# Latent attention followed by grouped ALiBi attention, with gates and output projections

A Trainium2 kernel in raw Bass, and a series of changes to it. Each change is traced through the code, then its result is given.

SP streams weights into the four-slot ring `raw`; ACT copies each slot to a high part in `w[0]`, DVE subtracts to get the low part in `w[1]`, and PE projects into the two halves of `acc`. After 17 input steps and two gate steps come eight latent-attention pairs, seven of eight steps and a last one of six, and the attention units of one pair run as four stages spread over the steps that follow it. An output projection of 32 steps follows, then eight band-attention pairs of 40 steps and a second output projection. Projected rows are squared by ACT into `rows`, summed and scaled by DVE, and turned for use as keys in `kT` and queries in `qT`. Each engine runs its own instruction stream, and semaphores with running counts order every hand-over.

## The inputs

The reference program's inputs, by name, type and shape:

~~~text
x: float32 [1, 256, 2048]
a_ln: float32 [1, 2048]
a_w_in: float32 [1, 2048, 3136]
a_ln_q: float32 [1, 512]
a_w_q_up: float32 [1, 512, 3072]
a_ln_kv: float32 [1, 512]
a_w_kv_up: float32 [1, 512, 4096]
a_q_norm: float32 [1, 192]
a_k_norm: float32 [1, 192]
a_w_o: float32 [1, 2048, 2048]
kv_ln: float32 [2048]
kv_w: float32 [2048, 12288]
kv_k_norm: float32 [3, 128]
b_ln: float32 [1, 2048]
b_w_in: float32 [1, 2048, 8192]
b_q_norm: float32 [1, 3, 128]
b_w_o: float32 [1, 2048, 2048]
~~~

## The kernel

This version passes the check below. Parts that the changes do not touch are left out, as marked.

~~~python
from contextlib import ExitStack
import numpy as np
import concourse.bass as bass
from concourse import mybir
F32 = mybir.dt.float32
F32R = mybir.dt.float32r
ALU = mybir.AluOpType
ACT = mybir.ActivationFunctionType
AX_X = mybir.AxisListType.X
P = 128
HP = P // 2
SEQ = 256
D = 2048
KC = D // P
TILES = SEQ // P
HEADS = 16
PAIRS = HEADS // 2
LORA = 512
LC = LORA // P
ROPE = 64
HALF = ROPE // 2
QK = P + ROPE
GROUPS = 3
EPS = 1e-6
NEG = -1e30
RING = 4
WARM = 3
STEP = 2 * 512
SET_UPS = 2 + 2
MLA_STEPS = 8
Q_STEP = 2 * 384
B_STEPS = 40
OUT_STEPS = 32
IN_STEPS = 2 * 8 + 1
FIRST_GATES = 2
MLA_0 = IN_STEPS + FIRST_GATES
LAST_STEPS = MLA_STEPS - FIRST_GATES
OUT_A_0 = MLA_0 + MLA_STEPS * (PAIRS - 1) + LAST_STEPS
GATE_FILLS = PAIRS // 2
KEYS_QUERIES, GATES = range(2)
B_0 = OUT_A_0 + OUT_STEPS
OUT_B_0 = B_0 + B_STEPS * PAIRS
LAST = OUT_B_0 + OUT_STEPS
B_QUARTERS = B_STEPS // 2
# ... lines 45 to 48 left out
OUT_FILLS = 4
OUT_ORDER = [(j, q) for j in (0, 1) for q in range(7)] + [(0, 7), (1, 7)] + [(j, q) for j in (2, 3) for q in range(8)]
OUT_FILL_END = [max(k for k, (j, _) in enumerate(OUT_ORDER) if j == fill) for fill in range(OUT_FILLS)]
Q01, K01, K2V0, V12, Q2GATE = range(5)
B_CHAINS = [(Q01, 3, 4), (K01, 7, 4), (K2V0, 11, 2), (Q2GATE, 19, 2)]
B_BLOCKS = [(Q01, 0, 6, 4), (K01, 1, 10, 2), (K2V0, 2, 14, 4)]
MLA_CHAIN_0 = 2
B_CHAIN_0 = MLA_CHAIN_0 + 2 * PAIRS
HALF_FILLS = 2 * OUT_FILLS
H_SQUARES_AT = (16, 18, 25)
H_TURNED_AT = (17, 19, 20, 22, 26, 28)
UNITS = 4
B_UNIT_0 = UNITS * PAIRS
B_ROUND_0 = 4 + 6 * PAIRS
def mla_round(i, k):
    return i * 6 - 1 + k
def mla_keys_of(u):
    return (u % TILES + 1) * P
def mla_prob_round(i, u):
    return mla_round(i, (1 if isinstance(i, int) and i == PAIRS else 2) + u)
def mla_units(i, s, later):
    return [(i - back, back % 2, stage, s + 8 * (back - 1) - 3 - stage)
            for back in (2, 1) if back <= later
            for stage in (3, 2, 1, 0) if 0 <= s + 8 * (back - 1) - 3 - stage < UNITS]
def b_round(i, k):
    return i * UNITS + (B_ROUND_0 - UNITS) + k
QUAD = P // 4
def b_units(s):
    return [(stage, s - 2 - stage) for stage in (3, 2, 1, 0) if 0 <= s - 2 - stage < UNITS]
def after_pairs(k):
    return (PAIRS - 1, 1, LAST_STEPS + k) if k < FIRST_GATES else (PAIRS, 0, k - FIRST_GATES)
B_LAST_SLOTS = [0, 1, 3, 5, 7, 9, 11, 12, 13]
def token_order():
    return np.arange(SEQ).reshape(HP, 2, TILES).transpose(2, 1, 0).reshape(-1)
GAIN_COLS = {}
_at = 0
for _n, _w in (("a_ln", KC), ("kv_ln", KC), ("b_ln", KC), ("ln_q", LC), ("ln_kv", LC), ("q_nope", 1), ("k_nope", 1),
# ... lines 86 to 88 left out
N_GAINS = _at
CONST_COLS = {}
# ... lines 91 to 96 left out
N_MLA_CONSTS = CONST_COLS["sin"][1]
BAND = SEQ + P
N_PHASE = 2 * TILES * BAND
assert _at <= N_PHASE
def build_program(nc, xT, x_later, x_tok, identity, consts, alibis, gains, w_in, w_pe, w_kv, w_gate_first, w_gate, w_q, w_out_a, w_b, w_out_b, out_tok):
    ctx = ExitStack()
    with ctx:
        def sb(name, shape, dt=F32):
            return ctx.enter_context(nc.sbuf_tensor(name, shape, dt))
        def sem(name):
            return ctx.enter_context(nc.semaphore(name))
        def split_pair(name, shape):
            return sb(name + "_hi", shape, F32R), sb(name + "_lo", shape, F32R)
# ... lines 110 to 124 left out
        v = sb("v", [P, TILES * 6 * P])
        gate = sb("gate", [P, 2, TILES, 2 * P])
        rows = sb("rows", [P, 2, TILES, 512])
        prob = sb("prob", [P, 2, 512])
        probT = sb("probT", [P, 512])
        q_ropes = (qT[:, 2 * 512:3 * 512], v[:, 2 * 512:3 * 512])
        og = sb("og", [P, 2, P])
        out = sb("out", [P, 2, P])
        half = sb("half", [P, 1])
        mhalf = sb("mhalf", [P, 8])
        ss = sb("ss", [P, 2, 8])
        ms = sb("ms", [P, 8])
        rms = sb("rms", [P, 8])
        x_ms = sb("x_ms", [P, TILES])
        x_eps = sb("x_eps", [P, TILES])
        tok_ss = sb("tok_ss", [P, 2 * TILES])
        h_ss = sb("h_ss", [P, TILES, OUT_FILLS])
        tok_sum = sb("tok_sum", [P, TILES])
        r = sb("r", [P, TILES])
# ... lines 144 to 148 left out
        acc = ctx.enter_context(nc.psum_tensor("acc", [P, 2, TILES, 512], F32))
        score = ctx.enter_context(nc.psum_tensor("score", [P, 512], F32))
        turn = ctx.enter_context(nc.psum_tensor("turn", [P, 512], F32))
        pv_bank = ctx.enter_context(nc.psum_tensor("pv_bank", [P, 512], F32))
        og_bank = ctx.enter_context(nc.psum_tensor("og_bank", [P, 512], F32))
# ... lines 154 to 156 left out
        def cst(name):
            a, b = CONST_COLS[name]
            return phase[:, a:b]
        def gn(name):
            a, b = GAIN_COLS[name]
            return gain[:, a:b]
# ... lines 163 to 169 left out
        def later_order(head_columns, tile):
            return head_columns.rearrange("p a (t h x j) -> p (a t) h x j", t=TILES, h=2, x=TILES)[:, :, :, tile]
# ... lines 172 to 179 left out
        def x_chunk(c):
            return x_parts[c // 4][:, (c % 4) * SEQ:(c % 4 + 1) * SEQ]
# ... lines 182 to 221 left out
        squares = sem("squares")
        sums = sem("sums")
        means = sem("means")
        rms_ready = sem("rms_ready")
        rows_ready = sem("rows_ready")
        turn_full = sem("turn_full")
        turn_read = sem("turn_read")
        blocked = sem("blocked")
        gained = sem("gained")
        rot_step = sem("rot_step")
        pe_T_ready = sem("pe_T_ready")
        pe_turned = sem("pe_turned")
        pe_ready = sem("pe_ready")
        pe_sums = sem("pe_sums")
        pe_rotated = sem("pe_rotated")
        pe_squares = sem("pe_squares")
        v_act = sem("v_act")
        v_dve = sem("v_dve")
        tables = sem("tables")
# ... lines 241 to 263 left out
        def _(sp):
            def load_x(m):
                sp.dma_start(x_two(m), xT[:, 2 * m:2 * m + 2]).then_inc(x_loaded[m], 16)
            def load(n, static_n, src, width):
                s = static_n % RING
                if static_n >= RING:
                    sp.wait_ge(lo_ready, step_count(n, static_n) - (RING - 1))
                sp.dma_start(raw[:, s, 0:width], src).then_inc(raw_full[s], 16)
            load_x(0)
            sp.dma_start(gain[:], gains).then_inc(gains_loaded, 16)
            load_x(1)
            for n in range(1, 2 * 8):
# ... lines 276 to 286 left out
            for m in range(2 * TILES):
                sp.wait_ge(tok_squares, m + 1)
                sp.dma_start(tok_parts[m], x_later[m]).then_inc(res_loaded, 16)
            def mla_pair(i, steps):
                for s in range(steps):
                    if s < 2:
                        load((i, MLA_STEPS), MLA_0 + s, w_kv[i, s], STEP)
                    elif s in (4, 5):
                        load((i, MLA_STEPS), MLA_0 + s, w_q[i, s - 4], Q_STEP)
                    else:
                        load((i, MLA_STEPS), MLA_0 + s, w_gate[i, s - 2 if s < 4 else s - 4], STEP)
# ... lines 298 to 339 left out
            def b_pair(i, attend):
                for s in range(B_QUARTERS):
                    if not attend and s == 2:
                        stream_rms(1)
                    for k, (_, at, units) in enumerate(B_CHAINS):
                        if s == at:
                            chain(i * 4 + (B_CHAIN_0 + k), units * TILES)
                    if attend and s == 13:
                        halve(i - 1)
# ... lines 349 to 356 left out
        def _(act):
# ... lines 358 to 373 left out
            def stream_squares(j):
# ... lines 375 to 378 left out
                last.then_inc(x_squares, 1)
            def stream_highs(dst, ln, m):
                act.wait_ge(h_turned, m + 1)
                for c in range(2):
# ... lines 383 to 385 left out
            def half_r(g):
                act.wait_ge(r_ready, g + 1)
                nc.scalar.activation(r_half[:], r[:], ACT.Copy, scale=0.5).then_inc(r_half_ready, 1)
            def chain_squares(c, buf, steps, pair, width):
                act.wait_ge(slot_used, steps)
                nc.scalar.activation(rows[:, buf, :, 0:width], acc[:, pair, :, 0:width], ACT.Square)\
                    .then_inc(squares, 1)
            def turned(rnd, dst, width, g=None):
                act.wait_ge(turn_full, rnd + 1)
                if g is None:
                    last = nc.scalar.activation(dst, turn[:, 0:width], ACT.Copy)
# ... lines 397 to 406 left out
            def unit_exp(U, u, width):
                act.wait_ge(top_ready, U + 1)
                nc.scalar.activation(prob[:, u % 2, 0:width], prob[:, u % 2, 0:width], ACT.Exp,
                                     bias=top_neg[:, u:u + 1], accum_out=den[:, u:u + 1])\
                    .then_inc(prob_ready, 1)
            def unit_turned(rnd, u, width):
                turned(rnd, probT[:, 0:width], width)
            def unit_store(U, i, u):
# ... lines 415 to 425 left out
            act.wait_ge(set_up, SET_UPS)
            nc.scalar.activation(half[:], half[:], ACT.Copy).then_inc(tables_loaded, 1)
            act.wait_ge(gains_loaded, 16)
            act.wait_ge(x_loaded[0], 16)
            nc.scalar.activation(xa[0][:, 0], x_chunk(0), ACT.Copy, scale=gn("a_ln")[:, 0:1]).then_inc(first_x_hi, 1)
            act.wait_ge(first_full, 16)
            nc.scalar.activation(w[0][:, 0, 0:STEP // 2], raw[:, 0, 0:STEP // 2], ACT.Copy).then_inc(first_hi, 1)
            nc.scalar.activation(xa[0][:, 1], x_chunk(1), ACT.Copy, scale=gn("a_ln")[:, 1:2]).then_inc(x_split, 1)
            act.wait_ge(raw_full[0], 16)
            nc.scalar.activation(w[0][:, 0, STEP // 2:STEP], raw[:, 0, STEP // 2:STEP], ACT.Copy).then_inc(hi_ready, 1)
            act.wait_ge(x_loaded[1], 16)
            nc.scalar.activation(xa[0][:, 2], x_chunk(2), ACT.Copy, scale=gn("a_ln")[:, 2:3]).then_inc(first_x_hi, 1)
            act.wait_ge(raw_full[1], 16)
            nc.scalar.activation(w[0][:, 1, 0:STEP // 2], raw[:, 1, 0:STEP // 2], ACT.Copy).then_inc(first_hi, 1)
            nc.scalar.activation(xa[0][:, 3], x_chunk(3), ACT.Copy, scale=gn("a_ln")[:, 3:4]).then_inc(x_split, 1)
            nc.scalar.activation(w[0][:, 1, STEP // 2:STEP], raw[:, 1, STEP // 2:STEP], ACT.Copy).then_inc(hi_ready, 1)
            for n in range(2, 4):
                x_highs(n)
                highs(n, n, count=1)
            for n in range(MLA_0):
# ... lines 446 to 457 left out
                if n == 16:
                    act.wait_ge(slot_used, IN_STEPS)
                    nc.scalar.activation(pe_T, acc[0:ROPE, 0, 0, 0:SEQ], ACT.Copy).then_inc(pe_T_ready, 1)
                if n == MLA_0 - 1:
                    latent_highs(1, 0)
# ... lines 463 to 472 left out
                highs(n + 4, n + 4, KC * ROPE if n + 4 == 16 else STEP, count=1)
            def gate_tanhs(steps, par, pair, col=0):
                act.wait_ge(slot_used, steps)
                for t in range(TILES):
                    last = nc.scalar.activation(gate[:, par, t], acc[:, pair, t, col:col + 2 * P], ACT.Tanh,
                                                scale=r_half[:, t:t + 1])
                last.then_inc(gate_tanh, 1)
            def mla_gate_tanhs(i):
                act.wait_ge(slot_used, i * MLA_STEPS + (MLA_0 + 4))
                for t in range(TILES):
                    last = nc.scalar.activation(gate[:, :, t], acc[:, GATES, t].rearrange("p (r d) -> p r d", r=2),
                                                ACT.Tanh, scale=r_half[:, t:t + 1])
                last.then_inc(gate_tanh, 1)
            def mla_keys(i, par):
                pair = KEYS_QUERIES
                chain_squares(i * 2 + MLA_CHAIN_0, MLA_CHAIN_0 % 2, i * MLA_STEPS + (MLA_0 + 2), pair, 2 * P)
                nc.scalar.activation(v[:, par * 512:par * 512 + 512].rearrange("p (t d) -> p t d", t=TILES),
                                     acc[:, pair, :, 2 * P:4 * P], ACT.Copy).then_inc(v_act, 1)
            def mla_keys_turned(par, rnd):
                base = par * 768
                act.wait_ge(turn_full, rnd + 1)
                nc.scalar.activation(kT[:, base:base + 512], turn[:], ACT.Copy, scale=gn("k_nope"))
                nc.scalar.activation(kT[:, base + 512:base + 768], og_bank[:, P:P + SEQ], ACT.Copy)\
                    .then_inc(turn_read, 1)
            def mla_queries_turned(par, rnd):
                act.wait_ge(turn_full, rnd + 1)
                nc.scalar.activation(qT[:, par * 512:(par + 1) * 512], turn[:], ACT.Copy, scale=gn("q_nope"))
                for h in range(2):
                    a, b = h * ROPE, (h + 1) * ROPE
                    last = nc.scalar.activation(q_ropes[par][a:b, h * SEQ:(h + 1) * SEQ], pv_bank[a:b, P:P + SEQ],
                                                ACT.Copy)
                last.then_inc(turn_read, 1)
            def mla_attend(i, s, later):
                for pair, _, stage, u in mla_units(i, s, later):
                    if stage == 3:
                        unit_store(pair * UNITS + u, pair, u)
                    if stage == 1:
                        unit_turned(mla_prob_round(i, u), u, mla_keys_of(u))
                    if stage == 0:
                        unit_exp(pair * UNITS + u, u, mla_keys_of(u))
            def mla_pair(i, par, later, steps=MLA_STEPS):
                for s in range(steps):
                    if s == 1:
                        mla_keys(i, par)
                    if s == 5:
                        chain_squares(i * 2 + (MLA_CHAIN_0 + 1), (MLA_CHAIN_0 + 1) % 2, i * MLA_STEPS + (MLA_0 + 6),
                                      KEYS_QUERIES, 384)
                    if s == 2 and later:
                        mla_queries_turned(1 - par, mla_round(i, 0))
                    if s == 3:
                        mla_keys_turned(par, mla_round(i, 1) if later else 4)
                    mla_attend(i, s, later)
                    highs((i, MLA_STEPS), MLA_0 + 4 + s, Q_STEP if s < 2 else STEP, count=1)
                    if s == 3 and par:
                        mla_gate_tanhs(i)
# ... lines 528 to 550 left out
            def b_attend(i, s):
# ... lines 552 to 557 left out
                for stage, u in b_units(s):
                    U = (i - 1) * UNITS + (B_UNIT_0 + u)
# ... lines 560 to 567 left out
            def b_pair(i, par, attend):
                for s in range(B_QUARTERS):
                    highs((i, B_STEPS), B_0 + 4 + 2 * s, count=1)
                    if not attend and s == 0:
                        stream_squares(OUT_FILLS - 1)
                    if not attend and s == 1:
                        for m in range(HALF_FILLS - 2, HALF_FILLS):
                            stream_highs(xb, "b_ln", m)
                            stream_highs(xa, "kv_ln", m)
                    if not attend and s == 3:
                        half_r(1)
                    if attend:
                        b_attend(i, s)
                    if s == 3:
                        n, pair = b_fill(i, par, Q01)
                        chain_squares(i * 4 + B_CHAIN_0, 0, n, pair, 512)
                    if s == 11:
                        act.wait_ge(blocked, i * 4 + 1)
                        for g in range(2):
                            gain_of(qT, g, q_gain)
                    if s == 7:
                        n, pair = b_fill(i, par, K01)
                        chain_squares(i * 4 + (B_CHAIN_0 + 1), 1, n, pair, 512)
                    if s == 11:
                        n, pair = b_fill(i, par, K2V0)
                        chain_squares(i * 4 + (B_CHAIN_0 + 2), 0, n, pair, 256)
                        for t in range(TILES):
                            last = nc.scalar.activation(v[:, t * 768:t * 768 + 256], acc[:, pair, t, 256:512],
                                                        ACT.Copy, scale=r[:, t:t + 1])
                        last.then_inc(v_act, 1)
                    if s == 19:
                        act.wait_ge(blocked, i * 4 + 2)
                        for g in range(2):
                            gain_of(kT, g, gn("k_group"))
                    if s == 15:
                        n, pair = b_fill(i, par, V12)
                        act.wait_ge(slot_used, n)
                        for dst, src, cols in band_values(pair, 0):
                            last = nc.scalar.activation(dst, acc[src, pair, 0, cols], ACT.Copy, scale=r[src, 0:1])
                        last.then_inc(v_act, 1)
                    if s == 19:
                        n, pair = b_fill(i, par, Q2GATE)
                        chain_squares(i * 4 + (B_CHAIN_0 + 3), 1, n, pair, 256)
                        gate_tanhs(n, 0, pair, 2 * P)
                    highs((i, B_STEPS), B_0 + 5 + 2 * s, count=1)
            def gain_of(x, g, gains):
                at = x[:, g * 512:(g + 1) * 512]
                nc.scalar.activation(at, at, ACT.Copy, scale=gains[:, g:g + 1]).then_inc(gained, 1)
            def band_store(U, i, u):
                act.wait_ge(out_made, U + 1)
                act.sem_inc(store_begun, 1)
                nc.scalar.activation(oT[0][:, bass.ds(i * 2 + u // 2, 1), (u % 2) * P:(u % 2 + 1) * P].rearrange(
                    "p a k -> p (a k)"), out[:, u % 2], ACT.Copy).then_inc(o_hi, 1)
            q_gain = gn("q_group")
            b_pair(0, 0, False)
            b_pair(1, 1, True)
            for t in range(0, (PAIRS - 2) // 2):
                b_pair(t * 2 + 2, 0, True)
                b_pair(t * 2 + 3, 1, True)
            for k in range(OUT_STEPS):
                if k in B_LAST_SLOTS:
                    b_attend(PAIRS, B_LAST_SLOTS.index(k))
                if k < OUT_STEPS - 4:
                    highs(OUT_B_0 + 4 + k, OUT_B_0 + 4 + k, count=1)
        @block.vector
        def _(dve):
            def lows(n, static_n, width=STEP):
                s = static_n % RING
                dve.wait_ge(hi_ready, step_count(n, static_n) + 1)
                nc.vector.tensor_tensor(w[1][:, s, 0:width], raw[:, s, 0:width], w[0][:, s, 0:width].bitcast(F32),
                                        ALU.subtract).then_inc(lo_ready, 1)
# ... lines 639 to 668 left out
            def stream_mean():
# ... lines 670 to 673 left out
                nc.vector.tensor_scalar(x_eps[:], tok_sum[:], EPS / D, EPS * EPS, ALU.mult, ALU.add).then_inc(x_scaled, 1)
            def chain_sums(c, buf, units, span, g):
                dve.wait_ge(squares, c + 1)
                n = TILES * units
# ... lines 678 to 718 left out
            def band_gate(U, u, g, gates_so_far):
                if u == 0:
                    dve.wait_ge(gate_done, gates_so_far)
                dve.wait_ge(den_ready, U + 1)
                nc.vector.tensor_scalar(og[:, u % 2], g, den_inv[:, u:u + 1], None, ALU.mult).then_inc(og_ready, 1)
            def band_out(U, u):
                dve.wait_ge(pv_ready, U + 1)
# ... lines 726 to 731 left out
            def unit_den(U, u):
                dve.wait_ge(prob_ready, U + 1)
                nc.vector.reciprocal(den_inv[:, u:u + 1], den[:, u:u + 1]).then_inc(den_ready, 1)
            def unit_out(U, u, g, gates_so_far):
# ... lines 736 to 741 left out
                nc.vector.scalar_tensor_tensor(out=og[:, u % 2], in0=pv, scalar=den_inv[:, u:u + 1], in1=g,
                                               op0=ALU.mult, op1=ALU.mult).then_inc(og_ready, 1)
            def gates(k, dst, pair, col=0):
                dve.wait_ge(gate_tanh, k + 1)
                nc.vector.scalar_tensor_tensor(out=dst, in0=dst, scalar=1.0, in1=acc[:, pair, :, col:col + 256],
                                               op0=ALU.add, op1=ALU.mult).then_inc(gate_step, 1)
                dve.wait_ge(gate_step, k + 1)
                for t in range(TILES):
                    last = nc.vector.tensor_scalar(dst[:, t], dst[:, t], r_half[:, t:t + 1], None, ALU.mult)
                last.then_inc(gate_done, 1)
            nc.vector.memset(probT[:], 1.0).then_inc(warm_set, 1)
            def x_lows(m):
                dve.wait_ge(x_split, m + 1)
                for c in (2 * m, 2 * m + 1):
                    last = x_low(c)
                last.then_inc(x_ready, 1)
            def x_low(c):
                return nc.vector.scalar_tensor_tensor(
                    out=xa[1][:, c], in0=x_chunk(c), scalar=gn("a_ln")[:, c:c + 1], in1=xa[0][:, c].bitcast(F32),
                    op0=ALU.mult, op1=ALU.subtract)
            dve.wait_ge(gains_loaded, 16)
            for n in range(2):
                dve.wait_ge(first_x_hi, n + 1)
# ... lines 765 to 770 left out
                dve.wait_ge(hi_ready, n + 1)
                nc.vector.tensor_tensor(w[1][:, n, STEP // 2:STEP], raw[:, n, STEP // 2:STEP],
                                        w[0][:, n, STEP // 2:STEP].bitcast(F32), ALU.subtract).then_inc(lo_ready, 1)
            for n in range(2, 8):
                x_lows(n)
                lows(n, n)
            for n in range(8, 13):
                lows(n, n)
            dve.wait_ge(loaded, 32)
            nc.vector.tensor_scalar(gn("q_nope"), gn("q_nope"), QK ** -0.5, None, ALU.mult).then_inc(tables, 1)
            nc.vector.tensor_scalar(gn("q_rope"), gn("q_rope"), QK ** -0.5, None, ALU.mult).then_inc(tables, 1)
            nc.vector.tensor_scalar(gn("q_group"), gn("q_group"), P ** -0.5, None, ALU.mult).then_inc(tables, 1)
            dve.wait_ge(tables, 3)
            for m2, name in enumerate(("q_rope", "k_rope")):
                for m in range(4):
                    g = gn(name)[:, (m // 2) * HALF:(m // 2 + 1) * HALF]
                    last = nc.vector.tensor_tensor(ropes[:, m2, m].rearrange("p (t d) -> p t d", t=TILES),
                                                   (cos, sin)[m % 2],
                                                   g.rearrange("p (t d) -> p t d", t=1).broadcast_to([P, TILES, HALF]),
                                                   ALU.mult)
                last.then_inc(tables, 1)
            def rotate(which, src, dst, units, step):
                def table(m):
                    return ropes[:, which, m].rearrange("p (t u d) -> p t u d", t=TILES, u=1).broadcast_to([P, TILES, units, HALF])
# ... lines 795 to 804 left out
            def latent_rows(c):
                dve.wait_ge(rms_ready, c + 1)
                nc.vector.tensor_tensor(rows[:, c], acc[:, c], rms[:, 0:TILES].rearrange("p (t d) -> p t d", d=1)
                                        .broadcast_to([P, TILES, LORA]), ALU.mult).then_inc(rows_ready, 1)
            for n in range(9, MLA_0):
                if n == 11:
# ... lines 811 to 820 left out
                if n == MLA_0 - 1:
                    latent_lows(1, 0)
                    latent_lows(1, 1)
                    dve.wait_ge(pe_ready, 1)
                    dve.wait_ge(tables, 5)
                    pe4 = k_pe.rearrange("p t (u d) -> p t u d", u=1)
                    rotate(1, pe4, k_per[:].rearrange("p t (u d) -> p t u d", u=1), 1, 0).then_inc(pe_rotated, 1)
# ... lines 828 to 830 left out
            def mla_key_sums(i):
                c = i * 2 + MLA_CHAIN_0
                dve.wait_ge(squares, c + 1)
                nc.vector.tensor_reduce(ss[:, 0, 0:4].rearrange("p (t u) -> p t u", t=TILES),
                                        rows[:, MLA_CHAIN_0 % 2, :, 0:256].rearrange("p t (u d) -> p t u d", u=2),
                                        AX_X, ALU.add).then_inc(sums, 1)
                dve.wait_ge(sums, c + 1)
                nc.vector.tensor_tensor(ss[:, 1, 0:4].rearrange("p (t u) -> p t u", t=TILES),
                                        ss[:, 0, 0:4].rearrange("p (t u) -> p t u", t=TILES),
                                        pe_ss[:].rearrange("p (t u) -> p t u", u=1).broadcast_to([P, TILES, 2]),
                                        ALU.add).then_inc(pe_sums, 1)
                dve.wait_ge(pe_sums, i + 1)
                nc.vector.tensor_scalar(ms[:, 0:4], ss[:, 1, 0:4], 1.0 / QK, EPS, ALU.mult, ALU.add)\
                    .then_inc(means, 1)
# ... lines 845 to 853 left out
            def mla_key_rows(i, par):
                c, pair, buf = i * 2 + MLA_CHAIN_0, KEYS_QUERIES, MLA_CHAIN_0 % 2
                dve.wait_ge(v_act, i + 1)
                chain_rows(c, buf, pair, 2, P)
                nc.vector.tensor_tensor(rows[:, buf, :, 256:384].rearrange("p t (u d) -> p t u d", u=2),
                                        k_per[:].rearrange("p t (u d) -> p t u d", u=1)
                                        .broadcast_to([P, TILES, 2, ROPE]),
                                        rms_of(2, ROPE), ALU.mult).then_inc(rows_ready, 1)
            def mla_query_rows(i, par):
                c, pair, buf = i * 2 + (MLA_CHAIN_0 + 1), KEYS_QUERIES, (MLA_CHAIN_0 + 1) % 2
                chain_rows(c, buf, pair, 2, QK).then_inc(rot_step, 1)
            def mla_query_rotate(i):
                buf = (MLA_CHAIN_0 + 1) % 2
                dve.wait_ge(rot_step, i * 2 + 2)
                rope = rows[:, buf, :, 0:2 * QK].rearrange("p t (u d) -> p t u d", u=2)[:, :, :, P:QK]
                rotate(0, rope, rows[:, buf, :, 2 * QK:2 * QK + P].rearrange("p t (u d) -> p t u d", u=2), 2, i * 2 + 2)\
                    .then_inc(rows_ready, 1)
            def mla_mask(i, u):
                n = mla_keys_of(u)
                unit_mask(i * UNITS + u, u, causal[:, SEQ - n:SEQ], n)
            def mla_out(i, par, u, gates_so_far):
                unit_out(i * UNITS + u, u, gate[:, par, u % 2, (u // 2) * P:(u // 2 + 1) * P], gates_so_far)
            def mla_gates(fill):
                dve.wait_ge(gate_tanh, fill + 1)
                for t in range(TILES):
                    last = nc.vector.scalar_tensor_tensor(out=gate[:, :, t], in0=gate[:, :, t], scalar=1.0,
                                                          in1=acc[:, GATES, t].rearrange("p (r d) -> p r d", r=2),
                                                          op0=ALU.add, op1=ALU.mult)
                last.then_inc(gate_step, 1)
                dve.wait_ge(gate_step, fill + 1)
                for t in range(TILES):
                    last = nc.vector.tensor_scalar(gate[:, :, t], gate[:, :, t], r_half[:, t:t + 1], None, ALU.mult)
                last.then_inc(gate_done, 1)
            def mla_attend(i, par, s, later, fill):
                for pair, back, stage, u in mla_units(i, s, later):
                    if stage == 3:
                        unit_low(pair * UNITS + u, pair, u)
                    if stage == 2:
                        mla_out(pair, (par + back) % 2, u, fill + par)
                    if stage == 1:
                        unit_den(pair * UNITS + u, u)
                    if stage == 0:
                        mla_mask(pair, u)
            def mla_pair(i, par, later, fill, steps=MLA_STEPS):
                for s in range(steps):
                    if s == 2:
                        mla_key_rows(i, par)
                        lows((i, MLA_STEPS), MLA_0 + 5, Q_STEP)
                    mla_attend(i, par, s, later, fill)
                    if s == 1:
                        mla_key_sums(i)
                    if s == 4 and par:
                        mla_gates(fill)
                    if s == 6:
                        mla_query_rows(i, par)
                        lows((i, MLA_STEPS), MLA_0 + 9)
                        mla_query_rotate(i)
                    if s == 5:
                        mla_query_sums(i)
                        if par:
                            lows((i, MLA_STEPS), MLA_0 + 8)
                    elif s != 1 and (s != 4 or not par):
                        lows((i, MLA_STEPS), MLA_0 + 4 + s, Q_STEP if s == 0 else STEP)
# ... lines 917 to 947 left out
            def b_gates(i, s):
                for stage, u in b_units(s):
                    if stage == 1:
                        U = (i - 1) * UNITS + (B_UNIT_0 + u)
# ... lines 952 to 968 left out
            def b_attend(i, s, par_before):
                if s == 0:
                    b_rows(i - 1, par_before, 3)
                    dve.wait_ge(rows_ready, i * 4 + B_CHAIN_0)
                    for n in range(16):
                        last = b_blocks(Q2GATE, 3, n)
                    last.then_inc(blocked, 1)
                for stage, u in b_units(s):
                    U = (i - 1) * UNITS + (B_UNIT_0 + u)
# ... lines 978 to 983 left out
            def b_rows(i, par, k):
# ... lines 985 to 989 left out
                chain_rows(i * 4 + (B_CHAIN_0 + k), (B_CHAIN_0 + k) % 2, (B_FILL_0 + par + f) % 2, units, P)\
                    .then_inc(rows_ready, 1)
            def b_pair(i, par, attend):
                for s in range(B_QUARTERS):
                    if attend:
                        b_gates(i, s)
                    lows((i, B_STEPS), B_0 + 4 + 2 * s)
                    if not attend and s == 1:
                        stream_lows(HALF_FILLS - 2)
                        stream_lows(HALF_FILLS - 1)
                    if not attend and s == 2:
                        stream_mean()
                    if attend:
                        b_attend(i, s, 1 - par)
                    for k, (_, at, units) in enumerate(B_CHAINS):
                        if s == at:
                            chain_sums(i * 4 + (B_CHAIN_0 + k), (B_CHAIN_0 + k) % 2, units, P, 1)
                        if s == at + 1:
                            b_rows(i, par, k)
                    for f, k, first, each in B_BLOCKS:
                        if first <= s < first + 16 // each:
                            if s == first:
                                dve.wait_ge(rows_ready, i * 4 + (B_CHAIN_0 + k + 1))
                            for n in range((s - first) * each, (s - first + 1) * each):
                                last = b_blocks(f, k, n)
                            if s == first + 16 // each - 1:
                                last.then_inc(blocked, 1)
                    if s == 15:
                        dve.wait_ge(slot_used, i * B_STEPS + (B_0 + 32))
                        pair = (B_FILL_0 + par + V12) % 2
                        for dst, src, cols in band_values(pair, 1):
                            last = nc.vector.tensor_scalar(dst, acc[src, pair, 1, cols], r[src, 1:2], None, ALU.mult)
                        last.then_inc(v_dve, 1)
                    if s == 19:
                        gates(i + GATE_FILLS, gate[:, 0], (B_FILL_0 + par + Q2GATE) % 2, 2 * P)
                    lows((i, B_STEPS), B_0 + 5 + 2 * s)
# ... lines 1026 to 1040 left out
        def _(pe):
# ... lines 1042 to 1059 left out
            def stream_turned(m):
# ... lines 1061 to 1067 left out
                last.then_inc(h_turned, 1)
            def turn_rows(rnd, blocks):
                if not isinstance(rnd, int) or rnd:
                    pe.wait_ge(turn_read, rnd)
                for src, col in blocks:
                    last = nc.tensor.transpose(turn[:, col:col + P], src, ident[:])
                last.then_inc(turn_full, 1)
            def unit_turn(U, u, rnd, width):
                pe.wait_ge(prob_ready, U + 1)
                turn_rows(rnd, [(prob[:, u % 2, k * P:(k + 1) * P], k * P) for k in range(width // P)])
            def unit_pv(U, u, rnd, values):
                pe.wait_ge(turn_read, rnd + 1)
                if u:
                    pe.wait_ge(og_ready, U)
# ... lines 1082 to 1091 left out
            def latent_turn(c, k):
                if k == 0:
                    pe.wait_ge(rows_ready, c + 1)
                if latent_bank(c, k) is turn and 2 * c + k:
                    pe.wait_ge(turn_read, 2 * c + k)
# ... lines 1097 to 1132 left out
            slot = use_step(n, n)
            pe.wait_ge(rows_ready, 1)
            for c in range(KC):
                last = three(acc[0:ROPE, 0, 0, 0:SEQ], lambda a: w[a][:, slot, c * ROPE:(c + 1) * ROPE],
                             lambda b: xa[b][:, c], c == 0, c == KC - 1)
            last.then_inc(slot_used, 1)
            def mla_gate(n, static_n, g):
                project(n, static_n, 1, GATES, xa, 2 * (g % 8), 2, 512, g % 8 == 0, g % 8 == 7)
            pe.wait_ge(rows_ready, 2)
            mla_gate(IN_STEPS, IN_STEPS, 0)
            latent_turn(1, 0)
            latent_turn(1, 1)
            pe.wait_ge(pe_T_ready, 1)
            for t in range(TILES):
                last = nc.tensor.transpose(score[:, t * ROPE:(t + 1) * ROPE], pe_T[:, t * P:(t + 1) * P],
                                           ident[0:ROPE, 0:ROPE])
            last.then_inc(pe_turned, 1)
            mla_gate(IN_STEPS + 1, IN_STEPS + 1, 1)
            def mla_turn(c, buf, rnd, rope_bank, head_step, rope_0):
                pe.wait_ge(rows_ready, c + 1)
                pe.wait_ge(turn_read, rnd)
                for h in range(2):
                    for t in range(TILES):
                        nc.tensor.transpose(turn[:, h * SEQ + t * P:h * SEQ + (t + 1) * P],
                                            rows[:, buf, t, h * head_step:h * head_step + P], ident[:])
                for t in range(TILES):
                    last = nc.tensor.transpose(rope_bank[:, P + t * P:P + (t + 1) * P],
                                               rows[:, buf, t, rope_0:rope_0 + P], ident[:])
                last.then_inc(turn_full, 1)
            def mla_score(U, par, u):
                k_0 = par * 768
# ... lines 1164 to 1176 left out
            def mla_attend(i, par, s, later):
                for pair, back, stage, u in mla_units(i, s, later):
                    rnd = mla_prob_round(i if back else i - 1, u)
                    U = pair * UNITS + u
                    if stage == 3:
                        unit_turn_out(U, u)
                    if stage == 2:
                        unit_pv(U, u, rnd, mla_values((par + back) % 2, u))
                    if stage == 1:
                        unit_turn(U, u, rnd, mla_keys_of(u))
                    if stage == 0:
                        if u == 0:
                            pe.wait_ge(turn_read, mla_round(i, 1))
                        mla_score(U, (par + back) % 2, u)
            def mla_queries_turned(i, par, rnd):
                mla_turn((i - 1) * 2 + (MLA_CHAIN_0 + 1), (MLA_CHAIN_0 + 1) % 2, rnd, pv_bank, QK, 2 * QK)
            def mla_pair(i, par, later, steps=MLA_STEPS):
                n = (i, MLA_STEPS)
                for s in range(steps):
                    if s == 0 and later:
                        pe.wait_ge(rot_step, i * 2)
                    if s == 4:
                        pe.wait_ge(rows_ready, i * 2 + (MLA_CHAIN_0 + 1))
                        pe.wait_ge(v_act, i + 1)
                    if s == 6 and par:
                        pe.wait_ge(gate_step, i // 2 + 1)
                    if s < 2:
                        project(n, MLA_0 + s, 1, KEYS_QUERIES, latents[0], 2 * s, 2, 512, s == 0, s == 1)
                    elif s in (4, 5):
                        project(n, MLA_0 + s, 1, KEYS_QUERIES, latents[1], 2 * (s - 4), 2, 384, s == 4, s == 5)
                    else:
                        mla_gate(n, MLA_0 + s, 4 * i + (s if s < 4 else s - 2))
                    if s == 2 and later:
                        mla_queries_turned(i, par, mla_round(i, 0))
                    mla_attend(i, par, s, later)
                    if s == 3:
                        mla_turn(i * 2 + MLA_CHAIN_0, MLA_CHAIN_0 % 2, mla_round(i, 1) if later else 4, og_bank, P, 2 * P)
            latents = [tuple(x[:, c] for x in lat) for c in range(2)]
            mla_pair(0, 0, 0)
            mla_pair(1, 1, 1)
            for t in range((PAIRS - 4) // 2):
                mla_pair(t * 2 + 2, 0, 2)
                mla_pair(t * 2 + 3, 1, 2)
            mla_pair(PAIRS - 2, 0, 2)
            mla_pair(PAIRS - 1, 1, 2, LAST_STEPS)
            def out_projection(step_0, fill_0, before, h_0, units, attend):
# ... lines 1223 to 1250 left out
            B_X = {Q01: xb, K01: xa, K2V0: xa, V12: xa, Q2GATE: xb}
            def b_score(U, u):
# ... lines 1253 to 1261 left out
                last.then_inc(scored, 1)
            def band_turn(U, u, rnd):
                pe.wait_ge(prob_ready, U + 1)
                pe.wait_ge(og_ready, U + 1)
                turn_rows(rnd, [(prob[:, u % 2, k * P:(k + 1) * P], k * P) for k in range(BAND // P)]
                          + [(og[:, u % 2], BAND)])
            def band_pv(U, B, u, rnd):
                h, t = u // 2, u % 2
                pe.wait_ge(turn_read, rnd + 1)
                pe.wait_ge(out_made, B)
                both = probT[:, 0:BAND].rearrange("p (a k) -> p a k", a=2)
# ... lines 1273 to 1280 left out
            def b_attend(i, s):
                for stage, u in b_units(s):
                    U = (i - 1) * UNITS + (B_UNIT_0 + u)
# ... lines 1284 to 1291 left out
            def accumulator_read(i, f, later_pair):
# ... lines 1293 to 1296 left out
                elif f == K01 and later_pair:
                    pe.wait_ge(rows_ready, rows)
                    pe.wait_ge(gate_step, i + GATE_FILLS)
                elif f in (Q01, K01):
                    pe.wait_ge(h_ready, 3 + f)
                elif f == K2V0:
                    pe.wait_ge(rows_ready, rows + 1)
                elif f == V12:
                    pe.wait_ge(rows_ready, rows + 2)
                else:
                    pe.wait_ge(rows_ready, rows + 3)
                    pe.wait_ge(v_act, i * 2 + (PAIRS + 1))
            def b_pair(i, par, attend):
                for s in range(B_QUARTERS):
                    f, q = s // 4, s % 4
                    if q == 0:
                        accumulator_read(i, f, attend)
                    if not attend and f == Q01:
                        pe.wait_ge(xb_ready, 2 * (q + 1))
                    if not attend and f == K01:
                        pe.wait_ge(x_ready, KC // 2 + 2 * (q + 1))
                    project((i, B_STEPS), B_0 + 2 * s, 2, (B_FILL_0 + par + f) % 2, B_X[f], 4 * q, 2, 512,
                            q == 0, q == 3)
                    if not attend and s == 0:
                        for m in range(HALF_FILLS - 2, HALF_FILLS):
                            stream_turned(m)
                    if attend:
                        b_attend(i, s)
# ... lines 1325 to 1360 left out
def kernel(**inputs):
# ... lines 1362 to 1392 left out
    def col(x, n):
        return x.reshape(n, P).T
# ... lines 1395 to 1406 left out
    args = [nc.dram_tensor(k, x.shape, mybir.dt.from_np(x.dtype), kind="ExternalInput").ap()
            for k, x in arrays.items()]
    args.append(nc.dram_tensor("out_tok", (P, TILES, D), F32, kind="ExternalOutput").ap())
# ... lines 1410 to 1415 left out
~~~

## The check

Each version is built for the chip and then run in the instruction-level simulator with its race detector on. The run must end, and the outputs must be finite and agree with the reference within bounds. A version can fail by a data race (a PSUM bank conflict among them), a semaphore race, a deadlock, NaN or inf, wrong values, a read of memory that it has not written, or a refusal by the build. The simulator fills memory that was never written with NaN and refuses most reads of bytes that still belong to an earlier tile.

## Change 1, to the kernel above

~~~diff
--- before.py
+++ after.py
@@ -73,6 +73,11 @@
 def b_round(i, k):
     return i * UNITS + (B_ROUND_0 - UNITS) + k
 QUAD = P // 4
+def key_turns(s, steps):
+    first = {3: 0, 4: 5, 5: 10} if steps == LAST_STEPS else {3: 0, 4: 3, 5: 6, 6: 10, 7: 13}
+    if s not in first:
+        return range(0)
+    return range(first[s], min([n for n in first.values() if n > first[s]], default=16))
 def b_units(s):
     return [(stage, s - 2 - stage) for stage in (3, 2, 1, 0) if 0 <= s - 2 - stage < UNITS]
 def after_pairs(k):
@@ -228,6 +233,7 @@
         turn_read = sem("turn_read")
         blocked = sem("blocked")
         gained = sem("gained")
+        key_turned = sem("key_turned")
         rot_step = sem("rot_step")
         pe_T_ready = sem("pe_T_ready")
         pe_turned = sem("pe_turned")
@@ -485,13 +491,14 @@
                 last.then_inc(gate_tanh, 1)
             def mla_keys(i, par):
                 pair = KEYS_QUERIES
+                if i:
+                    act.wait_ge(key_turned, i)
                 chain_squares(i * 2 + MLA_CHAIN_0, MLA_CHAIN_0 % 2, i * MLA_STEPS + (MLA_0 + 2), pair, 2 * P)
                 nc.scalar.activation(v[:, par * 512:par * 512 + 512].rearrange("p (t d) -> p t d", t=TILES),
                                      acc[:, pair, :, 2 * P:4 * P], ACT.Copy).then_inc(v_act, 1)
             def mla_keys_turned(par, rnd):
                 base = par * 768
                 act.wait_ge(turn_full, rnd + 1)
-                nc.scalar.activation(kT[:, base:base + 512], turn[:], ACT.Copy, scale=gn("k_nope"))
                 nc.scalar.activation(kT[:, base + 512:base + 768], og_bank[:, P:P + SEQ], ACT.Copy)\
                     .then_inc(turn_read, 1)
             def mla_queries_turned(par, rnd):
@@ -777,7 +784,8 @@
             for n in range(8, 13):
                 lows(n, n)
             dve.wait_ge(loaded, 32)
-            nc.vector.tensor_scalar(gn("q_nope"), gn("q_nope"), QK ** -0.5, None, ALU.mult).then_inc(tables, 1)
+            nc.vector.scalar_tensor_tensor(out=gn("q_nope"), in0=gn("q_nope"), scalar=QK ** -0.5, in1=gn("k_nope"),
+                                           op0=ALU.mult, op1=ALU.mult).then_inc(tables, 1)
             nc.vector.tensor_scalar(gn("q_rope"), gn("q_rope"), QK ** -0.5, None, ALU.mult).then_inc(tables, 1)
             nc.vector.tensor_scalar(gn("q_group"), gn("q_group"), P ** -0.5, None, ALU.mult).then_inc(tables, 1)
             dve.wait_ge(tables, 3)
@@ -894,6 +902,18 @@
                         unit_den(pair * UNITS + u, u)
                     if stage == 0:
                         mla_mask(pair, u)
+            def mla_key_turns(i, par, s, steps):
+                if s == 3:
+                    dve.wait_ge(rows_ready, i * 2 + (MLA_CHAIN_0 + 1))
+                for n in key_turns(s, steps):
+                    a, b = n // 4, n % 4
+                    src = rows[a * QUAD:(a + 1) * QUAD, MLA_CHAIN_0 % 2, :, 0:2 * P]\
+                        .rearrange("p t (u d) -> p t u d", d=P)[:, :, :, b * QUAD:(b + 1) * QUAD]
+                    dst = kT[b * QUAD:(b + 1) * QUAD, par * 768:par * 768 + 512]\
+                        .rearrange("p (u t d) -> p t u d", t=TILES, d=P)[:, :, :, a * QUAD:(a + 1) * QUAD]
+                    last = nc.vector.transpose(dst, src)
+                    if n == 15:
+                        last.then_inc(key_turned, 1)
             def mla_pair(i, par, later, fill, steps=MLA_STEPS):
                 for s in range(steps):
                     if s == 2:
@@ -904,6 +924,7 @@
                         mla_key_sums(i)
                     if s == 4 and par:
                         mla_gates(fill)
+                    mla_key_turns(i, par, s, steps)
                     if s == 6:
                         mla_query_rows(i, par)
                         lows((i, MLA_STEPS), MLA_0 + 9)
@@ -1148,10 +1169,10 @@
                                            ident[0:ROPE, 0:ROPE])
             last.then_inc(pe_turned, 1)
             mla_gate(IN_STEPS + 1, IN_STEPS + 1, 1)
-            def mla_turn(c, buf, rnd, rope_bank, head_step, rope_0):
+            def mla_turn(c, buf, rnd, rope_bank, head_step, rope_0, heads=2):
                 pe.wait_ge(rows_ready, c + 1)
                 pe.wait_ge(turn_read, rnd)
-                for h in range(2):
+                for h in range(heads):
                     for t in range(TILES):
                         nc.tensor.transpose(turn[:, h * SEQ + t * P:h * SEQ + (t + 1) * P],
                                             rows[:, buf, t, h * head_step:h * head_step + P], ident[:])
@@ -1186,6 +1207,7 @@
                         unit_turn(U, u, rnd, mla_keys_of(u))
                     if stage == 0:
                         if u == 0:
+                            pe.wait_ge(key_turned, pair + 1)
                             pe.wait_ge(turn_read, mla_round(i, 1))
                         mla_score(U, (par + back) % 2, u)
             def mla_queries_turned(i, par, rnd):
@@ -1210,7 +1232,7 @@
                         mla_queries_turned(i, par, mla_round(i, 0))
                     mla_attend(i, par, s, later)
                     if s == 3:
-                        mla_turn(i * 2 + MLA_CHAIN_0, MLA_CHAIN_0 % 2, mla_round(i, 1) if later else 4, og_bank, P, 2 * P)
+                        mla_turn(i * 2 + MLA_CHAIN_0, MLA_CHAIN_0 % 2, mla_round(i, 1) if later else 4, og_bank, P, 2 * P, 0)
             latents = [tuple(x[:, c] for x in lat) for c in range(2)]
             mla_pair(0, 0, 0)
             mla_pair(1, 1, 1)
~~~

The change moves the no-rope key transposes from PE and ACT to 32×32 `nc.vector.transpose` blocks from `rows` into `kT`, counted by `key_turned`, and folds `k_nope` into `q_nope`. Two things are to be checked: whether `mla_score` has finished with a half of `kT` before `mla_key_turns` rewrites it, and whether every later `chain_squares` into that `rows` buffer comes after its transposes.

The half of `kT` at `par * 768` that pair `i` rewrites was last read for pair `i - 2`, whose four `mla_score` calls PE issues during pair `i - 1` at `s` 3 to 6. At `s` 7 PE turns unit 3's probabilities, and `turn_rows` ends in `last.then_inc(turn_full, 1)`. The Trainium skill's TensorE page states that matmuls complete in program order, so this count covers the scores. ACT's `unit_turned` waits for it before pair `i` raises `v_act`, and `mla_key_rows` waits for `v_act` at `s` 2. The first transpose follows at `s` 3.

The sixteen transposes read buffer 0 of `rows` in DVE's FIFO, and block 15 raises `key_turned`. Before pair `i`'s squares, `act.wait_ge(key_turned, i)` counts pairs 0 to `i - 1`. For pair 7, `after_pairs(5)` gives `(PAIRS, 0, 3)`, where PE waits for `key_turned` 8, ahead of `stream_turned` in `b_pair`. ACT waits for that `h_turned` at `s` 1 and squares into buffer 0 at `s` 3. Each square follows the transposes it could overwrite.

Verdict: it passes the check.

Result: the version passed the check.

## Change 2, to the kernel above

~~~diff
--- before.py
+++ after.py
@@ -621,7 +621,7 @@
             q_gain = gn("q_group")
             b_pair(0, 0, False)
             b_pair(1, 1, True)
-            for t in range(0, (PAIRS - 2) // 2):
+            with act.Fori(0, (PAIRS - 2) // 2) as t:
                 b_pair(t * 2 + 2, 0, True)
                 b_pair(t * 2 + 3, 1, True)
             for k in range(OUT_STEPS):
@@ -899,11 +899,11 @@
                     if s == 2:
                         mla_key_rows(i, par)
                         lows((i, MLA_STEPS), MLA_0 + 5, Q_STEP)
+                    if s == 4 and par:
+                        mla_gates(fill)
                     mla_attend(i, par, s, later, fill)
                     if s == 1:
                         mla_key_sums(i)
-                    if s == 4 and par:
-                        mla_gates(fill)
                     if s == 6:
                         mla_query_rows(i, par)
                         lows((i, MLA_STEPS), MLA_0 + 9)
~~~

The change turns ACT's unrolled loop over the middle `b_pair` calls into an `act.Fori` loop, and in DVE's `mla_pair` runs `mla_gates` before `mla_attend`. Two things are to be checked: whether each wait count and `oT` index derived from `i` is right when `i` is a loop register, and whether `gate_tanh` reaches `fill + 1` without needing DVE's `mla_attend` of that step.

The loop makes `(PAIRS - 2) // 2` = 3 trips, so `i` takes the values 2 to 7, each with the same `par` as in the unrolled loop. In the printed body of `b_pair`, Python branches only on `s` and `attend`; `i` enters through linear expressions such as `i * 4 + 1`. DVE raises `blocked` four times a pair: `Q01` at `s` 9, `K01` then `K2V0` at `s` 17, and `Q2GATE` in the next pair's `b_attend`. The waits for `4i + 1` and `4i + 2` therefore fit every trip. `band_store` indexes `oT` by `bass.ds(i * 2 + u // 2, 1)`, a run-time start with a fixed length.

At DVE's `s` 3, `lows` waits for `hi_ready` of step `MLA_0 + 7`. ACT produces it after `mla_keys_turned` has waited for PE's `mla_turn`, which follows the pair's fourth projection. ACT's next call is `mla_gate_tanhs(i)`, whose only wait is `slot_used` for that projection, so `gate_tanh` needs nothing from DVE's step 4. That step's `mla_attend` holds only `unit_den` for unit 0 and `mla_mask` for unit 1; the next `mla_out` to read `gate` comes at `s` 5.

Verdict: it passes the check.

Result: the version passed the check.

## Change 3, on top of change 1

~~~diff
--- before.py
+++ after.py
@@ -136,6 +136,7 @@
         og = sb("og", [P, 2, P])
         out = sb("out", [P, 2, P])
         half = sb("half", [P, 1])
+        qk_gain = sb("qk_gain", [P, 1])
         mhalf = sb("mhalf", [P, 8])
         ss = sb("ss", [P, 2, 8])
         ms = sb("ms", [P, 8])
@@ -234,6 +235,7 @@
         blocked = sem("blocked")
         gained = sem("gained")
         key_turned = sem("key_turned")
+        qk_ready = sem("qk_ready")
         rot_step = sem("rot_step")
         pe_T_ready = sem("pe_T_ready")
         pe_turned = sem("pe_turned")
@@ -503,7 +505,8 @@
                     .then_inc(turn_read, 1)
             def mla_queries_turned(par, rnd):
                 act.wait_ge(turn_full, rnd + 1)
-                nc.scalar.activation(qT[:, par * 512:(par + 1) * 512], turn[:], ACT.Copy, scale=gn("q_nope"))
+                act.wait_ge(qk_ready, 1)
+                nc.scalar.activation(qT[:, par * 512:(par + 1) * 512], turn[:], ACT.Copy, scale=qk_gain[:])
                 for h in range(2):
                     a, b = h * ROPE, (h + 1) * ROPE
                     last = nc.scalar.activation(q_ropes[par][a:b, h * SEQ:(h + 1) * SEQ], pv_bank[a:b, P:P + SEQ],
@@ -757,6 +760,8 @@
                     last = nc.vector.tensor_scalar(dst[:, t], dst[:, t], r_half[:, t:t + 1], None, ALU.mult)
                 last.then_inc(gate_done, 1)
             nc.vector.memset(probT[:], 1.0).then_inc(warm_set, 1)
+            dve.wait_ge(gains_loaded, 16)
+            nc.vector.tensor_tensor(qk_gain[:], gn("q_nope"), gn("k_nope"), ALU.mult).then_inc(qk_ready, 1)
             def x_lows(m):
                 dve.wait_ge(x_split, m + 1)
                 for c in (2 * m, 2 * m + 1):
@@ -784,8 +789,7 @@
             for n in range(8, 13):
                 lows(n, n)
             dve.wait_ge(loaded, 32)
-            nc.vector.scalar_tensor_tensor(out=gn("q_nope"), in0=gn("q_nope"), scalar=QK ** -0.5, in1=gn("k_nope"),
-                                           op0=ALU.mult, op1=ALU.mult).then_inc(tables, 1)
+            nc.vector.tensor_scalar(gn("q_nope"), gn("q_nope"), QK ** -0.5, None, ALU.mult).then_inc(tables, 1)
             nc.vector.tensor_scalar(gn("q_rope"), gn("q_rope"), QK ** -0.5, None, ALU.mult).then_inc(tables, 1)
             nc.vector.tensor_scalar(gn("q_group"), gn("q_group"), P ** -0.5, None, ALU.mult).then_inc(tables, 1)
             dve.wait_ge(tables, 3)
~~~

The change computes the product of `q_nope` and `k_nope` early into a new `qk_gain`, signals `qk_ready`, scales the turned queries by it, and returns the `q_nope` table step to a plain scaling. Two things are to be checked: whether `qk_gain` is written from loaded gains before `mla_queries_turned` reads it, and whether the no-rope part of each score carries `QK ** -0.5` exactly once.

SP loads `gain` with `.then_inc(gains_loaded, 16)`, and DVE waits for 16 before the `tensor_tensor` that writes `qk_gain`. That instruction raises `qk_ready`, and ACT waits for it in `mla_queries_turned` before its copy takes `scale=qk_gain[:]`. The write and the read are ordered, and the gains are present when the product is formed.

That product stands right after the `probT` memset, when `gn("q_nope")` still holds the loaded gain. The line `nc.vector.tensor_scalar(gn("q_nope"), gn("q_nope"), QK ** -0.5, None, ALU.mult)` comes later on the same engine, after `dve.wait_ge(loaded, 32)`. It changes the table and leaves `qk_gain` as it was, while ACT's copy into `qT` no longer reads the table.

The key side carries no factor: `mla_key_turns` moves the normalised `rows` into `kT` unscaled. `QK` is 192, so the no-rope part of every score is too large by `192 ** 0.5`, about 13.9, while the rope part still gets its factor through `gn("q_rope")`. The softmax runs on wrongly weighted scores and the outputs leave the bounds.

Verdict: it gives wrong values.

Result: the version gave wrong values.

~~~text
output 0 (1, 256, 2048): relative error 1.261e+00 (under 2e-2 is asked for); farthest at (0, 172, 127): -143.7933349609375 for 240.8076171875
~~~
